# A change to a kernel

A Trainium2 kernel in Tile. Each change is traced through the code before it is run; then its result is given, and at the end why.

## The inputs

From the reference program:

~~~python
D_MODEL = 2048
BATCH = 1
SEQ = 256
DEPTH = 1
D_A = D_MODEL // 2
HEAD_SIZE = 64
N_HEADS_A = D_A // HEAD_SIZE
LORA_W = 64
LORA_A = 64
D_B = D_MODEL // 2
CONV_GROUPS = 16
CONV_WIDTH = 3
N_BRANCH = 2
RMS_EPS = 1e-6
GN_EPS = 64e-5
COLS_A = 3 * D_A + LORA_W + LORA_A
OFF_ZA = COLS_A
OFF_B = OFF_ZA + D_A
OFF_GATE = OFF_B + 4 * D_B
N_IN = OFF_GATE + N_BRANCH * D_MODEL
D_MIX = D_MODEL
D_HYENA = D_MIX // 2
D_ATTN = D_MIX - D_HYENA
N_DIFF_HEADS = 8
DIFF_HEAD_DIM = D_ATTN // (2 * N_DIFF_HEADS)
VAL_DIM = 2 * DIFF_HEAD_DIM
D_QK = 2 * N_DIFF_HEADS * DIFF_HEAD_DIM
D_IN = 3 * D_HYENA + 2 * D_QK + N_DIFF_HEADS * VAL_DIM
ROT_DIM = DIFF_HEAD_DIM // 4
ROPE_THETA = 500000.0
Q_BLOCK = 128
HYENA_ORDER = 2
SHORT_CONV = 3
FILTER_EMB = 33
FILTER_HIDDEN = 64
N_DIRS = 2
DECAY_TARGET = 1e-2
FAST_DECAY_PCT = 0.3
SLOW_DECAY_PCT = 1.5
MIN_DECAY = math.log(DECAY_TARGET) / SLOW_DECAY_PCT
MAX_DECAY = math.log(DECAY_TARGET) / FAST_DECAY_PCT
D_FF = 5632
LN_EPS = 1e-5
def setup_inputs(seed=0):
    out = dict(first_inputs(seed))
    for name, value in second_inputs(seed + 1).items():
        if name != "x":
            out[name + "_2"] = value
    return out
def setup_inputs(seed=0):
    import zlib
    import numpy as np
    out = dict(_drawn_inputs(seed))
    spreads = {}
    factors = {'ada_b': 3.705,
     'post_gain': 3.101,
     'w2': 3.316,
     'k_k': 8.0,
     'k_a': 3.841,
     'lnx_gain': 5.289,
     'lnx_bias': 8.0,
     'hyena_norm_g_2': 3.64,
     'lambda_q1_2': 4.078,
     'lambda_k1_2': 8.0,
     'lambda_k2_2': 8.0,
     'subln_g_2': 4.487,
     'ln2_b_2': 2.816,
     'ln3_b_2': 2.87}
    for name, (base, spread) in spreads.items():
        noise = np.random.default_rng([zlib.crc32(name.encode()), seed]).standard_normal(out[name].shape)
        drawn = base * np.exp(spread * noise) if base else spread * noise
        out[name] = __import__('jax').numpy.asarray(drawn.astype(out[name].dtype))
    for name, factor in factors.items():
        out[name] = (out[name] * factor).astype(out[name].dtype)
    return out
~~~

## The kernel

This version passes the check below. Parts that the changes do not touch are left out, as marked.

~~~python
import math
from contextlib import ExitStack
import numpy as np
import concourse.bass as bass
import concourse.tile as tile
from concourse import mybir
from concourse._compat import with_exitstack
F32 = mybir.dt.float32
F32R = mybir.dt.float32r
I32 = mybir.dt.int32
AF = mybir.ActivationFunctionType
ALU = mybir.AluOpType
AX = mybir.AxisListType
PSUM = bass.MemoryType.PSUM
DRAM = bass.MemoryType.DRAM
P = 128
D = 2048
T = 256
DA = 1024
DFF = 5632
NSLOT = 17
ALPHA = 2.0 ** 0.25
LAM_INIT = 0.8 - 0.6 * math.exp(0.0)
# ... lines 24 to 33 stand in the diff
    out = {}
    out["c_ident"] = np.eye(P, dtype=f)
    i = np.arange(P)
    q = np.arange(32)
    m = np.concatenate([q[:, None] < q[None, :], q[:, None] <= q[None, :]], axis=1)
    out["c_mask"] = np.tile(m, (4, 1)).astype(f)
    out["c_bd"] = ((i[:, None] // 64) == (i[None, :] // 64)).astype(f)
    sel = (i % 32 == 0).astype(f)
    out["c_sel"] = np.ascontiguousarray(sel[:, None])
    inv = 500000.0 ** (-np.arange(0, 16, 2) / 16.0)
    ang = np.arange(T)[:, None] * inv[None, :]
    cs = np.stack([np.cos(ang), np.sin(ang)], axis=1)
    out["c_rope"] = np.ascontiguousarray(
        cs.reshape(2, P, 2, 8).transpose(1, 0, 2, 3)
    ).astype(f)
# ... lines 49 to 55 left out
    deltas = np.abs(np.linspace(math.log(1e-2) / 1.5, math.log(1e-2) / 0.3, 1024))
# ... lines 57 to 67 left out
def block_kernel(ctx: ExitStack, tc: tile.TileContext, a: dict, y_out: bass.AP, dbg=None):
# ... lines 69 to 71 left out
    wp = ctx.enter_context(tc.tile_pool(name="wp", bufs=1))
    sp = ctx.enter_context(tc.tile_pool(name="sp", bufs=NSLOT))
    tp2 = ctx.enter_context(tc.tile_pool(name="tp2", bufs=1))
    mmp = ctx.enter_context(tc.tile_pool(name="mmp", bufs=4, space=PSUM))
    tpp = ctx.enter_context(tc.tile_pool(name="tpp", bufs=2, space=PSUM))
    dram = ctx.enter_context(tc.tile_pool(name="dram", bufs=1, space=DRAM))
    def dump(name, t):
        if dbg is not None and name in dbg:
            g_.dma_start(out=dbg[name], in_=t)
    def slot(shape, name, dt=F32):
        return sp.tile(shape, dt, tag="s", name=name)
    def big(name):
        return tp2.tile([P, 512], F32, tag="t2", bufs=3, name=name)
    def sml(name, n=256):
        return tp2.tile([P, n], F32, tag="t1", bufs=7, name=name)
    def evt(name, n=256):
        return tp2.tile([P, n], F32, tag="ev", bufs=4, name=name)
    def tiny(name, n=16):
        return tp2.tile([P, n], F32, tag="t0", bufs=8, name=name)
    turn = [0]
    def ps_tile(shape, name, tag=None):
        if tag is None:
            turn[0] ^= 1
            tag = turn[0]
        return tpp.tile(shape, F32, tag=("tp", "tq")[tag], name=name)
    def mm_tile(shape, name):
        return mmp.tile(shape, F32, tag="mm", name=name)
    def tt(out, x, y, op):
        return v_.tensor_tensor(out, x, y, op)
    def ts(out, x, s1, op0, s2=None, op1=None):
        if s2 is None:
            return v_.tensor_scalar(out, x, s1, None, op0)
        return v_.tensor_scalar(out, x, s1, s2, op0, op1)
    def stt(out, x, s, op0, y, op1):
        return v_.scalar_tensor_tensor(out, x, s, y, op0, op1)
    def act(out, x, f, **kw):
        return s_.activation(out, x, f, **kw)
    def split(x, hi, lo):
        act(hi, x, AF.Copy)
        tt(lo, x, hi.bitcast(F32), ALU.subtract)
    def cload(name, shape, src=None, eng=None):
# ... lines 113 to 135 stand in the diff
    sel = cload("c_sel", [P, 1])
    def packed(name, vecs, eng):
        rows = sum(ap.shape[0] for _, ap in vecs)
        assert rows <= P
        pk = sml(name, P)
        r = 0
        where = {}
        for key, ap in vecs:
            n = ap.shape[0]
            eng.dma_start(out=pk[r:r + n, :], in_=ap)
            where[key] = (r, n)
            r += n
        ps = ps_tile([P, P], name + "ps")
        te.transpose(ps[:, :rows], pk[:rows, :], ident[:rows, :rows])
# ... lines 150 to 172 left out
    def units(W, K, n0, nw):
        kr = 2048 // nw
        kh = kr // 2
        for k0 in range(0, K, kr):
            raw = wp.tile([P, 2048], F32, tag="raw", bufs=3, name="raw")
            rv = raw.rearrange("p (k n) -> p k n", n=nw)
            nc.sync.dma_start(
                out=rv,
                in_=W[k0 * P:(k0 + kr) * P, n0:n0 + nw].rearrange("(k p) n -> p k n", p=P),
            )
            for h in range(2):
                hi = wp.tile([P, 1024], F32R, tag="hi", bufs=3, name="hi")
                lo = wp.tile([P, 1024], F32R, tag="lo", bufs=3, name="lo")
                split(raw[:, h * 1024:(h + 1) * 1024], hi, lo)
                yield (
                    k0 + h * kh, kh,
                    hi.rearrange("p (k n) -> p k n", n=nw),
                    lo.rearrange("p (k n) -> p k n", n=nw),
                )
    def mm3(pt, x, hi, lo, t, kt, K):
        xh = x[:, 0, t * P:(t + 1) * P]
        xl = x[:, 1, t * P:(t + 1) * P]
# ... lines 195 to 201 stand in the diff
        while k < K:
            wide = first or (last and k + 6 >= K)
            n = min(6 if wide else 2, K - k)
            grp = [next(us) for _ in range(n // 2)]
            for seq in ([[0], [1]] if wide else [[0, 1]]):
                for k0, kh, hi, lo in grp:
                    for j in range(kh):
                        kt = k0 + j
                        x = xT(kt)
                        for t in seq:
                            mm3(pts[t], x, hi[:, j, :], lo[:, j, :], t, kt, K)
# ... lines 213 to 219 stand in the diff
            if kb and mid is not None:
                mid()
            for n in ns:
                for k0, kh, hi, lo in units(W[kb * P:ke * P], ke - kb, n * 512, 512):
                    for j in range(kh):
                        kt = kb + k0 + j
                        x = xT(kt)
                        for t in range(2):
# ... lines 228 to 234 stand in the diff
            for j in range(kh):
                kt = k0 + j
                x = xT(kt)
                te.matmul(pt, lhsT=hi[:, j, f * P:(f + 1) * P], rhs=x, start=kt == 0, stop=False)
                te.matmul(pt[:, 0, :], lhsT=lo[:, j, f * P:(f + 1) * P], rhs=x[:, 0, :],
# ... lines 240 to 254 stand in the diff
        return lambda kt: tiles[kt // 4][:, kt % 4]
    def put_T(src, dst, t):
        ps = ps_tile([P, 4, P], "putT")
        for i in range(4):
            te.transpose(ps[:, i, :], src[:, i * P:(i + 1) * P], ident)
        split(ps, dst[:, :, 0, t * P:(t + 1) * P], dst[:, :, 1, t * P:(t + 1) * P])
    def rsqrt(r, v, t):
        ts(r.bitcast(I32), v.bitcast(I32), 1, ALU.logical_shift_right)
        ts(r.bitcast(I32), r.bitcast(I32), -1, ALU.mult, 0x5F3759DF, ALU.add)
        for _ in range(3):
            tt(t, r, r, ALU.mult)
            stt(t, t, -0.5, ALU.mult, v, ALU.mult)
            stt(r, t, 1.5, ALU.add, r, ALU.mult)
    def rstd_of(out, ssum, scale, eps_):
# ... lines 269 to 273 left out
        ts(vt[:, :n], ssum, scale, ALU.mult, eps_, ALU.add)
# ... lines 275 to 285 left out
    def x_side():
# ... lines 287 to 290 left out
        for t in range(2):
# ... lines 292 to 295 left out
            for i in range(4):
                xs = big("xs")
                ts(xs, xn[t][:, i * 512:(i + 1) * 512], rs[:, t:t + 1], ALU.mult)
                ps = ps_tile([P, 4, P], "xT", 0)
# ... lines 300 to 305 left out
    def filter_side():
# ... lines 307 to 353 left out
        for o in range(2):
            oh = slice(o * 64, (o + 1) * 64)
            for ch in range(2):
                c5 = slice(ch * 512, (ch + 1) * 512)
# ... lines 358 to 360 left out
                for e in range(2):
                    for d in range(2):
# ... lines 363 to 365 left out
                        tt(ft[:, e, d, :], ps, dec[:, e, c5], ALU.mult)
                        if d == 1 and e == 0:
                            v_.memset(ft[0:1, e, 1, :], 0.0)
                        yield 0.6
                    tt(su[e], ft[:, e, 0, :], ft[:, e, 1, :], ALU.add)
                    tt(ft[:, e, 0, :], ft[:, e, 0, :], ft[:, e, 1, :], ALU.subtract)
                    yield 1.2
                for r in range(2):
                    ps = [ps_tile([P, 512], f"fk{e}", 0) for e in range(2)]
                    for e in range(2):
                        te.matmul(ps[e], lhsT=fwd_[:, e, r, :], rhs=ft[:, e, 0, :] if r else su[e],
                                  start=True, stop=True)
                    od = ft[:, r, 1, :]
                    act(od, ps[1], AF.Copy)
                    tt(K4[:, r, :], ps[0], od, ALU.add)
# ... lines 381 to 387 stand in the diff
            raw = wp.tile([P, 2048], F32, tag="raw", bufs=3, name="raw")
            rv = raw.rearrange("p (k n) -> p k n", n=512)
            nc.sync.dma_start(
                out=rv,
                in_=a["ada_w"][0, u * 512:(u + 1) * 512, n0:n0 + 512].rearrange("(k p) n -> p k n", p=P),
            )
            for g in range(4):
                te.matmul(pa[32 * g:32 * g + 32, :], lhsT=crep[:, u * 4 + g, :], rhs=rv[:, g, :],
                          start=u == 0, stop=u == 3)
            tick(ADA_SPARE)
        row = big("adarow")
        act(row, pa, AF.Copy)
        ps = ps_tile([P, 4], "adac", 1)
        for i in range(4):
            te.matmul(ps[:, i:i + 1], lhsT=row[:, i * P:(i + 1) * P], rhs=sel[:, 0:1], start=True, stop=True)
        return ps
    w_in = a["w_in"][0]
    def mixed(out, ps, m):
        s = evt("mixs")
        halves(s, ps)
        q = evt("mixq", 258)
# ... lines 409 to 414 stand in the diff
        return of(hT), w_in, 16, n0 + c * 512, 512, lambda f, ps: done(c * 4 + f, ps)
    pts0 = [mm_tile([P, 2, T], "pt") for _ in range(4)]
    us0 = units(w_in, 16, 0, 512)
    held = []
    def r0_products():
        while held:
            t_unit(pts0, of(hT), held.pop(0), 16, lambda f, ps: mixed(rm[:, f, :], ps, f))
    Gc = const.tile([P, 16], F32, name="Gc")
    Sc = const.tile([P, 16], F32, name="Sc")
    for n in range(4):
        c4 = slice(n * 4, n * 4 + 4)
        ps = ada_col(D + n * 512)
        tt(Gc[:, c4], ps, ad1[:, c4], ALU.add)
        tt(Gc[:, c4], Gc[:, c4], col["pre_gain"][:, c4], ALU.mult)
        r0_products()
# ... lines 430 to 436 stand in the diff
            ts(x, x, Gc[:, k:k + 1], ALU.mult, Sc[:, k:k + 1], ALU.add)
            split(x, hT[n][:, k % 4, 0, :], hT[n][:, k % 4, 1, :])
    for i in range(4):
        dump(f"hT{i}", hT[i].bitcast(F32))
    r0_products()
    def spectra_side():
        for (o, ch), K4 in K4s.items():
            nc.sync.dma_start(out=Kf[o, ch], in_=K4)
            yield 1.5
    col.update(packed("pk2", [
        ("conv_w", a["conv_w"][0].rearrange("w (r p) -> (w r) p", p=P)),
        ("hcw", a["hyena_conv_w_2"][0].rearrange("w (r p) -> (w r) p", p=P)),
        ("hcb", rows_of(a["hyena_conv_b_2"][0])),
    ], g_))
# ... lines 451 to 469 left out
    t_chunk(of(hT), w_in, 16, 3072, 128, lambda f, ps: mixed(xwa, ps, 24))
    def decay_side():
        dc.update({z: slot([P, 8, T], z) for z in ("Pd", "Pi", "Aa")})
        Pd, Pi, Aa = dc["Pd"], dc["Pi"], dc["Aa"]
        act(xwa[0:64, :], xwa[0:64, :], AF.Tanh)
        W = [slot([P, 8, T], f"W{i}") for i in range(2)]
        for j in range(8):
            js = slice(j * P, (j + 1) * P)
            pl = ps_tile([P, T], "pl", 0)
            te.matmul(pl, lhsT=lora[0:64, js], rhs=xwa[0:64, :], start=True, stop=True)
            act(W[0][:, j, :], pl, AF.Sigmoid, bias=col["w0"][:, j:j + 1])
            pA = ps_tile([P, T], "pA", 1)
            te.matmul(pA, lhsT=lora[64:128, js], rhs=xwa[64:128, :], start=True, stop=True)
            act(Aa[:, j, :], pA, AF.Sigmoid, bias=col["a0"][:, j:j + 1])
            yield 0.4
        e4 = 0.25 * math.exp(-0.5)
        st = slot([P, 8, T], "scan1")
        g_.memset(st, 0.0)
        for h in range(2):
            hs = slice(4 * h, 4 * h + 4)
            act(W[1][:, hs, :], W[0][:, hs, :], AF.Exp, scale=e4)
            act(W[0][:, hs, :], W[0][:, hs, :], AF.Exp, scale=-e4)
            for w, dst in ((W[0], Pd), (W[1], Pi)):
                wh = w[:, hs, :]
                act(wh, wh, AF.Square)
                act(wh, wh, AF.Square)
                w0_ = wh.rearrange("p j (c t) -> p (j c) t", t=32)[:, :, 0]
                s0_ = st[:, hs, :].rearrange("p j (c t) -> p (j c) t", t=32)[:, :, 0]
                v_.tensor_copy(s0_, w0_)
                v_.memset(w0_, 0.0)
                fl = [z.rearrange("p j t -> p (j t)") for z in (dst[:, hs, :], wh, st[:, hs, :])]
                v_.tensor_tensor_scan(fl[0], fl[1], fl[2], 0.0, ALU.mult, ALU.add)
                yield 1.4
            for j in range(4 * h, 4 * h + 4):
                z = sml("pinv")
                tt(z, Pd[:, j, :], Pi[:, j, :], ALU.mult)
                ts(z, z, -1.0, ALU.mult, 2.0, ALU.add)
                tt(Pi[:, j, :], Pi[:, j, :], z, ALU.mult)
                yield 0.9
            v_.tensor_copy(PC[:, hs, :], Pd[:, hs, :].rearrange("p j (c t) -> p j c t", t=32)[:, :, :, 31])
        dump("Pd", Pd)
        dump("Aa", Aa)
# ... lines 512 to 524 left out
    def k_side(hf):
# ... lines 526 to 530 left out
        AR.append(ar)
        pk = ps_tile([P, 4, 2, 2], "pnorm", 0)
        for g in range(4):
            j = 4 * hf + g
            sq = sml("ksq")
            act(sq, km[:, j, :], AF.Square, scale=col["k_k"][:, j:j + 1])
# ... lines 537 to 543 left out
        for g in range(4):
# ... lines 545 to 563 left out
            act(ka, Aa[:, j, :], AF.Identity, scale=col["k_a"][:, j:j + 1], bias=oka[:, j:j + 1])
# ... lines 565 to 567 left out
    def r_side(hf):
        for g in range(4):
            j = 4 * hf + g
            r = rm[:, j, :]
            tt(AR[hf][:, g, 1, :], r, dc["Pd"][:, j, :], ALU.mult)
            tt(r, r, km[:, j, :], ALU.mult)
            bdr = sml("bdr", 128)
            act(bdr, bd, AF.Copy, scale=col["r_k"][:, j:j + 1])
            pb = ps_tile([P, T], "pbon", 0)
            te.matmul(pb, lhsT=bdr, rhs=r, start=True, stop=True)
            act(r, pb, AF.Copy)
            yield 0.7
    def lr_side(hf):
        if not LR:
            LR["b"] = slot([P, 32, 64], "LRb")
            LR["k"] = slot([P, 32, 64], "LRk")
        for z in "bk":
            for m in range(2):
                ps = ps_tile([P, 8, 64], "plr", m)
                r = slice(64 * m, 64 * m + 64)
                for c in range(8):
                    for g in range(4):
                        te.matmul(
                            ps[32 * g:32 * g + 32, c, :].rearrange("p (a t) -> p a t", a=2),
                            lhsT=lt[z][r, 4 * hf + g, c * 32:c * 32 + 32],
                            rhs=AR[hf][r, g, :, c * 32:c * 32 + 32],
                            start=True, stop=True,
                        )
                o0 = hf * 16 + m * 8
                tt(LR[z][:, o0:o0 + 8, :], ps, mask.unsqueeze(1).to_broadcast([P, 8, 64]), ALU.mult)
                yield 0.7
    N = {}
    def nat_side(z, src):
        N[z] = slot([P, 8, 4, 64], "N" + z)
        for hf in range(2):
            yield from nat_half(src, N[z], hf)
    def bonus_side():
        for j in range(8):
            tt(rm[:, j, :], rm[:, j, :], vT[:, j, :], ALU.mult)
            yield 0.4
    sol = {}
    def solve_side():
        LX = slot([P, 2, 32, 32], "LX")
        Lp, X = LX[:, 0], LX[:, 1]
        TX = slot([P, 2, 1024], "TX")
        sol["S"] = TX[:, 0, :].rearrange("p (i j v) -> p i j v", i=2, j=8)
        sol["XT"] = XT = TX[:, 1, :].rearrange("p (c t) -> p c t", t=32)
        v_.transpose(Lp, LR["b"][:, :, 0:32].rearrange("p c t -> p t c"))
        g_.memset(X, 0.0)
        g_.memset(X.rearrange("p a b -> p (a b)")[:, 0:1024:33], 1.0)
        yield 1.2
        for t in range(1, 32):
            tm = TX[:, 0, 0:t * t].rearrange("p (j i) -> p j i", i=t)
            tt(tm, X[:, 0:t, 0:t].rearrange("p i j -> p j i"),
               Lp[:, t, 0:t].unsqueeze(1).to_broadcast([P, t, t]), ALU.mult)
            v_.tensor_reduce(X[:, t, 0:t], tm, AX.X, ALU.add)
            yield 0.2 + 0.0021 * t * t
        v_.transpose(XT.rearrange("p c t -> p t c"), X)
        yield 1.2
# ... lines 627 to 631 left out
    def by_m():
        hs = list(heads())
        return [hs[i * 4:i * 4 + 4] for i in range(4)]
    def chain_side():
        sol["Y"] = Y = slot([P, 8, 4, 64], "Y")
        Bn, Kn, Vn, XT = N["b"], N["k"], N["v"], sol["XT"]
        S = None
        for c in range(8):
            cs = slice(c * 32, c * 32 + 32)
            def cm(m):
                return (m // 2) * 16 + (m % 2) * 8 + c
            pz = [ps_tile([P, 2, 64], f"pz{i}", i) for i in range(2)]
            for hs in by_m():
                for m, g, hf, r, j, q in hs:
                    te.matmul(pz[m % 2][q, hf, :], lhsT=LR["k"][q, cm(m), 0:32], rhs=Vn[q, c, m, :],
                              start=True, stop=c == 0)
                if c:
                    for m, g, hf, r, j, q in hs:
                        te.matmul(pz[m % 2][q, hf, :], lhsT=AR[hf][r, g, 0, cs], rhs=S[r, j, :],
                                  start=False, stop=True)
# ... lines 652 to 664 stand in the diff
                for m, g, hf, r, j, q in heads():
                    te.matmul(pst[g][r, hf, :], lhsT=Kn[q, c, m, :], rhs=Vn[q, c, m, :], start=True, stop=False)
                    te.matmul(pst[g][r, hf, :], lhsT=Bn[q, c, m, :], rhs=U[q, m, :], start=False, stop=True)
                Sn = sol["S"][:, c % 2]
                pcb = PC[:, :, c].rearrange("p (h g) -> p h g", g=4)
                for g in range(4):
                    sg_ = Sn.rearrange("p (h g) v -> p h g v", g=4)[:, :, g, :]
                    if c:
                        so = S.rearrange("p (h g) v -> p h g v", g=4)[:, :, g, :]
                        tt(sg_, so, pst[g], ALU.add)
# ... lines 675 to 681 stand in the diff
                    te.matmul(py[m % 2][q, hf, :], lhsT=LR["k"][q, cm(m), 32:64], rhs=Vn[q, c, m, :],
                              start=True, stop=False)
                for m, g, hf, r, j, q in hs:
                    te.matmul(py[m % 2][q, hf, :], lhsT=LR["b"][q, cm(m), 32:64], rhs=U[q, m, :],
                              start=False, stop=c == 0)
                if c:
                    for m, g, hf, r, j, q in hs:
                        te.matmul(py[m % 2][q, hf, :], lhsT=AR[hf][r, g, 1, cs], rhs=S[r, j, :],
                                  start=False, stop=True)
# ... lines 691 to 697 stand in the diff
        Y = sol["Y"]
        Yv = Y.rearrange("p c m v -> p (c m) v")
        mu = tp2.tile([P, 32], F32, tag="gn", bufs=2, name="gmu")
        var = tp2.tile([P, 32], F32, tag="gn", bufs=2, name="gvar")
        ysq = slot([P, 32, 64], "ysq")
        for q in range(2):
            h = slice(16 * q, 16 * q + 16)
            v_.tensor_reduce(mu[:, h], Yv[:, h, :], AX.X, ALU.add)
            ts(mu[:, h], mu[:, h], 1.0 / 64, ALU.mult)
            yield 1.2
            tt(Yv[:, h, :], Yv[:, h, :], mu[:, h].unsqueeze(2).to_broadcast([P, 16, 64]), ALU.subtract)
            act(ysq[:, h, :], Yv[:, h, :], AF.Square)
            yield 1.1
            v_.tensor_reduce(var[:, h], ysq[:, h, :], AX.X, ALU.add)
            rstd_of(var[:, h], var[:, h], 1.0 / 64, GN_EPS)
# ... lines 713 to 715 left out
        for hf in range(2):
            ya = slot([P, 4, 2, T], f"yaT{hf}", F32R)
            yaT.append(ya)
            pss = []
            for cb in range(2):
# ... lines 721 to 724 left out
                pss.append(ps)
# ... lines 726 to 738 left out
    ybT = []
    def yb_side():
        for i in range(2):
            yb = slot([P, 4, 2, T], f"ybT{i}", F32R)
            ybT.append(yb)
            for g in range(4):
                split(bg[:, 4 * i + g, :], yb[:, g, 0, :], yb[:, g, 1, :])
                yield 0.4
        for i in range(2):
            dump(f"ybT{i}", ybT[i].bitcast(F32))
    gpl = []
    def gate_side():
        gp = slot([P, D], "gp")
        gpl.append(gp)
        def load(n, u):
            raw = wp.tile([P, 2048], F32, tag="raw", bufs=3, name="raw")
            rv = raw.rearrange("p (k n) -> p k n", n=512)
            n0 = 2 * D + n * 512
            nc.sync.dma_start(
                out=rv, in_=a["ada_w"][0, u * 512:(u + 1) * 512, n0:n0 + 512].rearrange("(k p) n -> p k n", p=P))
            return rv
        for n in range(4):
# ... lines 761 to 774 stand in the diff
            g_.dma_start(out=pg, in_=a["post_gain"][0, c5].partition_broadcast(P))
            ps = ps_tile([P, 512], "pgate")
            te.matmul(ps, lhsT=ones, rhs=gp[:, c5], start=True, stop=True)
# ... lines 778 to 803 stand in the diff
        s = evt("hbs")
        halves(s, ps)
        tt(u[:, 2:258], s, cg[:, j, :], ALU.mult)
        y = evt("cy")
        act(y, u[:, 2:258], AF.Copy, scale=col["conv_w"][:, 16 + j:17 + j])
# ... lines 809 to 821 stand in the diff
        for n in range(4):
            nat_chunk(of(hT), w_in, 16, base + n * 512,
                      lambda t, ps, n=n: act(dst[t][:, n * 512:(n + 1) * 512], ps, AF.Sigmoid))
    sgb = [slot([P, D], f"sgb{t}") for t in range(2)]
    gate_chunks(10368, sgb)
    za = slot([P, 8, T], "za")
    def za_done(j, ps):
        s = evt("zs")
        halves(s, ps)
# ... lines 831 to 852 stand in the diff
    for t in range(2):
        g_.dma_start(out=xr[t], in_=a["x"][0, t * P:(t + 1) * P, :])
    x1 = [slot([P, D], f"x1_{t}") for t in range(2)]
    x1T = xtiles("x1T")
    oss = const.tile([P, 2, 4], F32, name="oss")
    def wo_done(t, ps, n):
        c5 = slice(n * 512, (n + 1) * 512)
        jk = big("ojunk")
        act(jk, ps, AF.Square, accum_out=oss[:, t, n:n + 1])
        tt(x1[t][:, c5], ps, gp[:, c5], ALU.mult)
        if n == 3:
            rt = tiny("ort", 1)
            v_.tensor_reduce(rt, oss[:, t, :], AX.X, ALU.add)
            rstd_of(rt, rt, 1.0 / D, RMS_EPS)
# ... lines 867 to 870 left out
    for n in range(4):
        nat_chunk(of(mT), a["w_out"][0], 16, n * 512, lambda t, ps, n=n: wo_done(t, ps, n), last=n == 3)
    for t in range(2):
        dump(f"x1_{t}", x1[t])
    if dbg is not None and "stop1" in dbg:
# ... lines 876 to 881 left out
    def layer_norm_tail(t, res, stats, gb, nxt, last_out=None):
# ... lines 883 to 886 left out
        for i in range(4):
# ... lines 888 to 892 left out
            if last_out is not None:
# ... lines 894 to 896 left out
        if last_out is None:
            act(res[t], res[t], AF.Copy, scale=ALPHA)
    def ffn(xT, res, wg, wu, wd, key, nxt, last_out=None):
        hTs = []
        for c in range(DFF // 512):
# ... lines 902 to 905 left out
            nat_chunk(of(xT), wg, 16, c * 512, g_done, first=c == 0)
            ht = slot([P, 4, 2, T], f"hT_{key}{c}", F32R)
            hTs.append(ht)
# ... lines 909 to 911 left out
            nat_chunk(of(xT), wu, 16, c * 512, u_done)
        stats = const.tile([P, 2, 4, 6], F32, name="st_" + key)
        def d_done(t, ps, n):
            c5 = slice(n * 512, (n + 1) * 512)
            stt(res[t][:, c5], ps, 0.5, ALU.mult, res[t][:, c5], ALU.add)
            v_.bn_stats(stats[:, t, n, :], res[t][:, c5])
# ... lines 918 to 920 left out
        for n in range(4):
            nat_chunk(of(hTs), wd, DFF // P, n * 512, lambda t, ps, n=n: d_done(t, ps, n), last=n == 3)
# ... lines 923 to 929 left out
    for t in range(2):
        act(x1[t], x1[t], AF.Copy, scale=ALPHA)
    x2T_ = lazy("x2T")
    ffn(x1T, x1, a["ffn1_w_gate_2"][0], a["ffn1_w_up_2"][0], a["ffn1_w_down_2"][0], "ln1", x2T_)
    x2T, x2 = x2T_(), x1
    for i in range(4):
        dump(f"x2T{i}", x2T[i].bitcast(F32))
    w_in2 = a["w_in_2"][0]
    hv = [slot([P, 8, T], nm) for nm in ("hv", "hg1", "hg2")]
    def hy_done(z, j, ps):
        u = evt("hu", 258)
        g_.memset(u[:, 0:1], 0.0)
        g_.memset(u[:, 257:258], 0.0)
        s = u[:, 1:257]
        halves(s, ps)
        dst = hv[z][:, j, :]
        cw, jj = col["hcw"], 8 * z + j
# ... lines 947 to 952 stand in the diff
    g_.dma_start(out=hyx[:, 512:1024], in_=a["c_inv"].rearrange("p e r f -> p (e r f)"))
    un = hyx[:, 1024:2048].rearrange("p (e n) -> p e n", e=2)
    def hyena_side(o, h):
        K4 = slot([P, 4, 512], f"K4{o}{h}")
        g_.dma_start(out=K4, in_=Kf[o, h])
        for e in range(2):
            ps = ps_tile([P, 4, P], "toN", 0)
            for i in range(4):
                te.transpose(ps[:, i, :], hv[0][:, h * 4 + i, e::2], ident)
            act(un[:, e, :], ps.rearrange("p a b -> p (a b)"), AF.Copy)
        yield 0.5
        PM = slot([P, 4, 512], f"PM{o}{h}")
        for r in range(2):
            pe = [ps_tile([P, 512], f"hU{e}", 0) for e in range(2)]
# ... lines 967 to 1003 left out
    def hyena_norm():
        ya = [slot([P, 4, 2, T], f"yT2_{i}", F32R) for i in range(2)]
        pr = ps_tile([P, 2], "hrms", 0)
        for t in range(2):
            for j in range(8):
                sq = sml("hsq", P)
                act(sq, hv[0][:, j, t * P:(t + 1) * P], AF.Square)
                te.matmul(pr[:, t:t + 1], lhsT=sq, rhs=ones[:, 0:1], start=j == 0, stop=j == 7)
            yield 0.3
        R = tiny("hr", 2)
        rstd_of(R, pr, 1.0 / DA, LN_EPS)
        yield 0.8
        pb = ps_tile([P, T], "hrb", 0)
        for t in range(2):
            te.matmul(pb[:, t * P:(t + 1) * P], lhsT=R[:, t:t + 1].to_broadcast([P, P]), rhs=ident,
                      start=True, stop=True)
        hr = sml("hrs")
        act(hr, pb, AF.Copy)
        for j in range(8):
            w = sml("hyw")
            stt(w, hv[0][:, j, :], col["hng"][:, j:j + 1], ALU.mult, hr, ALU.mult)
            split(w, ya[j // 4][:, j % 4, 0, :], ya[j // 4][:, j % 4, 1, :])
            yield 0.8
        yT2.extend(ya)
        for i in range(2):
            dump(f"yT2_{i}", ya[i].bitcast(F32))
# ... lines 1030 to 1045 left out
        sinb = rope[:, t, 1, :].unsqueeze(1).to_broadcast([P, 8, 8])
        rp = sml("rp", 128).rearrange("p (i h d) -> p i h d", i=2, h=8)
        r1, r2 = rp[:, 0], rp[:, 1]
        x1_, x2_ = x[:, :, 0:8], x[:, :, 8:16]
        tt(r1, x2_, sinb, ALU.mult)
        tt(r2, x1_, sinb, ALU.mult)
        tt(x1_, x1_, cosb, ALU.mult)
        tt(x1_, x1_, r1, ALU.subtract)
        tt(x2_, x2_, cosb, ALU.mult)
        tt(x2_, x2_, r2, ALU.add)
    def qk_done(t, ps, i, h):
        x = big("qn")
        act(x, ps, AF.Copy)
        roped(x.rearrange("p (h d) -> p h d", d=64), t)
        pt = ps_tile([P, 4, P], "qkT", 1)
# ... lines 1061 to 1066 stand in the diff
    def score_side(hs):
        if not wT:
            wT.extend(slot([P, 8, 2, P], f"wT{t}") for t in range(2))
        for h in hs:
            for t in range(2):
                mx = tiny("mx", 2)
                e = big("ex").rearrange("p (m k) -> p m k", m=2)
                sm = tiny("sme", 2)
                for m in range(2):
                    r = slice(64 * m, 64 * m + 64)
                    pS = ps_tile([P, T], "pS", 1)
                    te.matmul(pS, lhsT=qkT[0][r, h, t * P:(t + 1) * P], rhs=qkT[1][r, h, :], start=True, stop=True)
                    v_.tensor_reduce(mx[:, m:m + 1], pS, AX.X, ALU.max)
                    ts(mx[:, m:m + 1], mx[:, m:m + 1], -0.125, ALU.mult)
                    act(e[:, m, :], pS, AF.Exp, scale=0.125, bias=mx[:, m:m + 1], accum_out=sm[:, m:m + 1])
                yield 0.8
                v_.reciprocal(sm, sm)
                tt(sm[:, 1:2], sm[:, 1:2], nlam, ALU.mult)
                ts(e[:, 0, :], e[:, 0, :], sm[:, 0:1], ALU.mult)
                stt(e[:, 0, :], e[:, 1, :], sm[:, 1:2], ALU.mult, e[:, 0, :], ALU.add)
                pw = ps_tile([P, 2, P], "pw", 1)
                for k in range(2):
                    te.transpose(pw[:, k, :], e[:, 0, k * P:(k + 1) * P], ident)
                act(wT[t][:, h], pw, AF.Copy)
                yield 0.8
    vn = []
    def attend_side():
        for hh in range(2):
            yb = slot([P, 4, 2, T], f"yT2_{2 + hh}", F32R)
            yT2.append(yb)
            for t in range(2):
                po = ps_tile([P, 4, P], "po", 1)
                for i in range(4):
                    h = hh * 4 + i
                    for k in range(2):
                        te.matmul(po[:, i, :], lhsT=wT[t][:, h, k, :], rhs=vn[0][:, k, h * P:(h + 1) * P],
                                  start=k == 0, stop=k == 1)
                xv = big("ao").rearrange("p (h d) -> p h d", d=P)
                act(xv, po, AF.Copy)
                f = big("aof")
                fv = f.rearrange("p (h d) -> p h d", d=P)
                sh = tiny("ash", 4)
                for i in range(4):
                    act(fv[:, i, :], xv[:, i, :], AF.Square, accum_out=sh[:, i:i + 1])
                rstd_of(sh, sh, 1.0 / P, LN_EPS)
                yield 1.0
                tt(xv, xv, sh.unsqueeze(2).to_broadcast([P, 4, P]), ALU.mult)
                ps = ps_tile([P, 4, P], "aoT", 1)
                for k in range(4):
                    te.transpose(ps[:, k, :], xv[:, k, :], ident)
                act(fv, ps, AF.Copy, scale=sub8)
                split(fv, yb[:, :, 0, t * P:(t + 1) * P], yb[:, :, 1, t * P:(t + 1) * P])
                yield 1.4
# ... lines 1120 to 1150 stand in the diff
        c5 = slice(n * 512, (n + 1) * 512)
        tt(x2[t][:, c5], ps, x2[t][:, c5], ALU.add)
        v_.bn_stats(st2[:, t, n, :], x2[t][:, c5])
        if n == 3:
            layer_norm_tail(t, x2, st2, gb2, x3T_())
    gb2 = ln_consts("ln2")
    nat_pair(of(yT2), a["w_out_2"][0], 16, 8, (0, 1), wo2_done, mid=flush)
    for n in range(2, 4):
        nat_chunk(of(yT2), a["w_out_2"][0], 16, n * 512, lambda t, ps, n=n: wo2_done(t, ps, n), last=n == 3)
    x3T = x3T_()
    for i in range(4):
        dump(f"x3T{i}", x3T[i].bitcast(F32))
    ffn(x3T, x2, a["ffn2_w_gate_2"][0], a["ffn2_w_up_2"][0], a["ffn2_w_down_2"][0], "ln3",
        lambda: None, last_out=y_out)
_INS = [
    "x", "c", "ada_w", "ada_b", "pre_gain", "post_gain", "w_in", "mu_shift", "w0", "w2", "a0", "a2",
    "k_k", "k_a", "r_k", "lnx_gain", "lnx_bias", "conv_w", "p_a", "p_b", "w_out", "ffn1_w_gate_2",
# ... lines 1168 to 1188 left out
~~~

## The check

Each version is built for the chip and then run in the instruction-level simulator with its race detector on. The run must end, and the outputs must be finite and agree with the reference within bounds. A version can fail by a data race, a semaphore race, a deadlock, NaN or inf, wrong values, a read of memory that it has not written, or a refusal by the build. The simulator fills memory that was never written with NaN and refuses most reads of bytes that still belong to an earlier tile. Tile gives a tile its slot at its first write; tiles of one tag take their slots in the order in which the code first writes them, while other ready work may be reordered; a deadlock over slots is found when the kernel is built.

## Change 1, to the kernel above

~~~diff
--- before.py
+++ after.py
@@ -24,10 +24,7 @@
 RMS_EPS = 1e-6
 GN_EPS = 64e-5
 LN_EPS = 1e-5
-NAT_SPARE = 1.2
-T_SPARE = 0.9
-ADA_SPARE = 1.6
-HY_SPARE = 1.0
+ADA_SPARE = 1.2
 MAGIC = 1.5 * 2.0 ** 23
 def constants():
     f = np.float32
@@ -113,23 +110,40 @@
         t = const.tile(shape, F32, name=name)
         (eng or nc.sync).dma_start(out=t, in_=a[name] if src is None else src)
         return t
-    sides = []
+    lanes = [[], []]
     credit = [0.0]
-    def tick(us):
-        credit[0] = min(credit[0] + us, 2.0)
-        while sides and credit[0] > 0:
-            c = next(sides[0], None)
-            if c is None:
-                sides.pop(0)
-            else:
-                credit[0] -= c
+    SPARE = 1.35
+    def side(lane, *gens):
+        lanes[lane] += gens
+    def charge(us):
+        credit[0] -= us
+    def tick(scale=1):
+        credit[0] = min(credit[0] + SPARE * scale, SPARE)
+        ready = [0, 1]
+        while credit[0] > 0 and ready:
+            for q in list(ready):
+                c = None
+                while lanes[q] and c is None:
+                    c = next(lanes[q][0], None)
+                    if c is None:
+                        lanes[q].pop(0)
+                if c is None:
+                    ready.remove(q)
+                    continue
+                credit[0] -= abs(c)
+                if c < 0:
+                    ready.remove(q)
+                if credit[0] <= 0:
+                    break
     def flush(upto=None):
-        while sides:
-            g = sides.pop(0)
-            for _ in g:
-                pass
-            if g is upto:
-                return
+        for q in lanes:
+            if upto is None or upto in q:
+                while q:
+                    g = q.pop(0)
+                    for _ in g:
+                        pass
+                    if g is upto:
+                        return
     crow = sml("crow", P)[0:16, :]
     nc.sync.dma_start(out=crow, in_=a["c"].rearrange("o (r p) -> (o r) p", p=P))
     ident = cload("c_ident", [P, P])
@@ -195,7 +209,7 @@
         te.matmul(pt, lhsT=xh, rhs=hi, start=kt == 0, stop=False)
         te.matmul(pt, lhsT=xh, rhs=lo, start=False, stop=False)
         te.matmul(pt, lhsT=xl, rhs=hi, start=False, stop=kt == K - 1)
-    def nat_chunk(xT, W, K, n0, done, first=False, last=False, spare=NAT_SPARE):
+    def nat_chunk(xT, W, K, n0, done, first=False, last=False):
         pts = [mm_tile([P, 512], "pn") for _ in range(2)]
         us = units(W, K, n0, 512)
         k = 0
@@ -213,7 +227,7 @@
                             if kt == K - 1:
                                 done(t, pts[t])
             k += n
-            tick(spare * (n // 2))
+            tick(n // 2)
     def nat_pair(xT, W, K, Kh, ns, done, mid=None):
         pts = {n: [mm_tile([P, 512], "pn") for _ in range(2)] for n in ns}
         for kb, ke in ((0, Kh), (Kh, K)):
@@ -228,7 +242,7 @@
                             mm3(pts[n][t], x, hi[:, j, :], lo[:, j, :], t, kt, K)
                             if kt == K - 1:
                                 done(t, pts[n][t], n)
-                    tick(NAT_SPARE)
+                    tick()
     def t_unit(pts, xT, unit, K, done):
         k0, kh, hi, lo = unit
         for f, pt in enumerate(pts):
@@ -240,15 +254,16 @@
                           start=False, stop=kt == K - 1)
             if k0 + kh == K:
                 done(f, pt)
-    def t_chunk(xT, W, K, n0, nw, done, spare=T_SPARE):
+    def t_chunk(xT, W, K, n0, nw, done):
         pts = [mm_tile([P, 2, T], "pt") for _ in range(nw // P)]
         for unit in units(W, K, n0, nw):
             t_unit(pts, xT, unit, K, done)
-            tick(spare)
+            tick()
     def halves(out, ps):
         t = evt("hsum")
         act(t, ps[:, 1, :], AF.Copy)
         tt(out, ps[:, 0, :], t, ALU.add)
+        charge(0.4)
     def xtiles(name):
         return [slot([P, 4, 2, T], f"{name}{i}", F32R) for i in range(4)]
     def of(tiles):
@@ -381,7 +396,7 @@
                     tt(K4[:, 2 + r, :], ps[0], od, ALU.subtract)
                     yield 1.2
     xsd = x_side()
-    sides += [xsd, filter_side()]
+    side(0, xsd, filter_side())
     def ada_col(n0):
         pa = ps_tile([P, 512], "pada", 1)
         for u in range(4):
@@ -409,6 +424,7 @@
         g_.memset(q[:, 0:1], 0.0)
         act(q[:, 1:257], s, AF.Copy, scale=col["mu"][:, m:m + 1])
         stt(out, s, omu[:, m:m + 1], ALU.mult, q[:, 0:256], ALU.add)
+        charge(0.4)
     hT = xtiles("hT")
     rm = slot([P, 8, T], "rm")
     def part(n0, done, c):
@@ -430,7 +446,7 @@
         held += [next(us0) for _ in range(2)]
         ps = ada_col(n * 512)
         tt(Sc[:, c4], ps, col["ada_shift"][:, c4], ALU.add)
-        if n == 0 and xsd in sides:
+        if n == 0:
             flush(xsd)
         for k in range(4 * n, 4 * n + 4):
             x = xraw[k // 8][:, k % 8, :]
@@ -652,13 +668,13 @@
             Z = sml("Z").rearrange("p (h m v) -> p h m v", h=2, m=2)
             for i in range(2):
                 v_.tensor_copy(Z[:, :, i, :], pz[i])
-            yield 1.0
+            yield -0.4
             pu = ps_tile([P, 4, 64], "pu", 0)
             for m, g, hf, r, j, q in heads():
                 te.matmul(pu[q, m, :], lhsT=XT[q, cm(m), :], rhs=Z[q, hf, m % 2, :], start=True, stop=True)
             U = sml("U").rearrange("p (m v) -> p m v", m=4)
             v_.tensor_copy(U, pu)
-            yield 1.0
+            yield -0.35
             Sn = None
             if c < 7:
                 pst = [ps_tile([P, 2, 64], f"pst{g}", g % 2) for g in range(4)]
@@ -675,7 +691,7 @@
                     else:
                         v_.tensor_copy(sg_, pst[g])
                 tt(Sn, Sn, PC[:, :, c].unsqueeze(2).to_broadcast([P, 8, 64]), ALU.mult)
-                yield 1.6
+                yield -1.4
             py = [ps_tile([P, 2, 64], f"py{i}", i) for i in range(2)]
             for hs in by_m():
                 for m, g, hf, r, j, q in hs:
@@ -691,7 +707,7 @@
             for i in range(2):
                 act(Y[:, c, i::2, :], py[i], AF.Copy)
             S = Sn
-            yield 0.8
+            yield 0.1
         dump("Y", Y)
     yaT = []
     def norm_side():
@@ -761,14 +777,14 @@
             c5 = slice(n * 512, (n + 1) * 512)
             for u in range(4):
                 rv = load(n, u)
-                yield 1.0
+                yield -0.01
                 for g in range(4):
                     k = u * 4 + g
                     if k:
                         stt(gp[:, c5], rv[:, g, :], ccol[:, k:k + 1], ALU.mult, gp[:, c5], ALU.add)
                     else:
                         ts(gp[:, c5], rv[:, g, :], ccol[:, 0:1], ALU.mult)
-                yield 2.0
+                yield -2.65
             gb_ = big("gateb")
             g_.dma_start(out=gb_, in_=adab[2 * D + n * 512:2 * D + (n + 1) * 512].partition_broadcast(P))
             pg = big("postg")
@@ -778,26 +794,27 @@
             tt(gb_, gb_, ps, ALU.add)
             tt(gp[:, c5], gb_, pg, ALU.mult)
             yield 1.2
-    sides += [spectra_side(), decay_side()]
+    side(0, spectra_side(), decay_side())
     t_chunk(*part(0, lambda j, ps: mixed(rm[:, j, :], ps, j), 1))
     km = slot([P, 8, T], "km")
     for c in range(2):
         t_chunk(*part(1024, lambda j, ps: mixed(km[:, j, :], ps, 8 + j), c))
-        sides += [k_side(c), r_side(c), lr_side(c)]
+        side(0, k_side(c), r_side(c), lr_side(c))
     def bk_side():
         yield from nat_side("b", lt["b"])
         yield from nat_side("k", lt["k"])
-    sides.append(bk_side())
+    side(0, bk_side())
     vT = slot([P, 8, T], "vT")
     for c in range(2):
         t_chunk(*part(2048, lambda j, ps: mixed(vT[:, j, :], ps, 16 + j), c))
-    sides += [nat_side("v", vT), bonus_side(), solve_side(), chain_side(), gate_side()]
+    side(0, nat_side("v", vT), bonus_side(), solve_side(), chain_side())
+    side(1, gate_side())
     bg = slot([P, 8, T], "bg")
     for c in range(2):
-        t_chunk(*part(4224, lambda j, ps: halves(bg[:, j, :], ps), c), spare=1.1)
+        t_chunk(*part(4224, lambda j, ps: halves(bg[:, j, :], ps), c))
     cg = slot([P, 8, T], "cg")
     for c in range(2):
-        t_chunk(*part(5248, lambda j, ps: halves(cg[:, j, :], ps), c), spare=1.1)
+        t_chunk(*part(5248, lambda j, ps: halves(cg[:, j, :], ps), c))
     def hb_done(j, ps):
         u = evt("u", 258)
         g_.memset(u[:, 0:2], 0.0)
@@ -809,13 +826,15 @@
         stt(y, u[:, 1:257], col["conv_w"][:, 8 + j:9 + j], ALU.mult, y, ALU.add)
         stt(y, u[:, 0:256], col["conv_w"][:, j:j + 1], ALU.mult, y, ALU.add)
         tt(bg[:, j, :], bg[:, j, :], y, ALU.mult)
+        charge(1.4)
     def zb_done(j, ps):
         s = evt("zbs")
         halves(s, ps)
         act(s, s, AF.Silu)
         tt(bg[:, j, :], s, bg[:, j, :], ALU.mult)
+        charge(0.35)
     for c in range(2):
-        t_chunk(*part(6272, hb_done, c), spare=0.5)
+        t_chunk(*part(6272, hb_done, c))
     for c in range(2):
         t_chunk(*part(7296, zb_done, c))
     def gate_chunks(base, dst):
@@ -831,22 +850,22 @@
         act(za[:, j, :], s, AF.Silu)
     for c in range(2):
         t_chunk(*part(3200, za_done, c))
-    sides += [norm_side(), yb_side()]
-    yb_gen = sides[-1]
+    side(0, norm_side())
+    side(1, yb_side())
     sga = [slot([P, D], f"sga{t}") for t in range(2)]
     gate_chunks(8320, sga)
-    if yb_gen in sides:
-        flush(yb_gen)
+    flush()
     mT = xtiles("mT")
     for n in range(4):
         c5 = slice(n * 512, (n + 1) * 512)
         nat_chunk(of(yaT), a["p_a"][0], 8, n * 512,
-                  lambda t, ps, c5=c5: tt(sga[t][:, c5], sga[t][:, c5], ps, ALU.mult), spare=0.8)
+                  lambda t, ps, c5=c5: (tt(sga[t][:, c5], sga[t][:, c5], ps, ALU.mult), charge(0.6)))
         def pb_done(t, ps, c5=c5, n=n):
             tt(sgb[t][:, c5], sgb[t][:, c5], ps, ALU.mult)
             tt(sga[t][:, c5], sga[t][:, c5], sgb[t][:, c5], ALU.add)
             put_T(sga[t][:, c5], mT[n], t)
-        nat_chunk(of(ybT), a["p_b"][0], 8, n * 512, pb_done, spare=0.8)
+            charge(1.9)
+        nat_chunk(of(ybT), a["p_b"][0], 8, n * 512, pb_done)
     flush()
     gp = gpl[0]
     xr = [slot([P, D], f"xr{t}") for t in range(2)]
@@ -947,6 +966,7 @@
         act(dst, s, AF.Identity, scale=cw[:, 24 + jj:25 + jj], bias=col["hcb"][:, jj:jj + 1])
         stt(dst, u[:, 0:256], cw[:, jj:jj + 1], ALU.mult, dst, ALU.add)
         stt(dst, u[:, 2:258], cw[:, 48 + jj:49 + jj], ALU.mult, dst, ALU.add)
+        charge(0.8)
     hyx = slot([P, 2048], "hyx")
     fwd, cinv = [hyx[:, i * 512:(i + 1) * 512].rearrange("p (e r f) -> p e r f", e=2, r=2) for i in range(2)]
     g_.dma_start(out=hyx[:, 0:512], in_=a["c_fwd"].rearrange("p e r f -> p (e r f)"))
@@ -1061,6 +1081,7 @@
         for k in range(4):
             te.transpose(pt[:, k, :], x[:, k * P:(k + 1) * P], ident)
         act(qkT[i][:, h * 4:h * 4 + 4, t * P:(t + 1) * P], pt, AF.Copy)
+        charge(0.7)
     def qk_chunk(i, h, **kw):
         nat_chunk(of(x2T), w_in2, 16, 3072 + i * 1024 + h * 512, lambda t, ps: qk_done(t, ps, i, h), **kw)
     wT = []
@@ -1120,31 +1141,31 @@
         for i in range(2, 4):
             dump(f"yT2_{i}", yT2[i].bitcast(F32))
     def hy_chunk(z, h):
-        t_chunk(of(x2T), w_in2, 16, z * 1024 + h * 512, 512, lambda f, ps: hy_done(z, 4 * h + f, ps), spare=HY_SPARE)
+        t_chunk(of(x2T), w_in2, 16, z * 1024 + h * 512, 512, lambda f, ps: hy_done(z, 4 * h + f, ps))
     qk_chunk(0, 0, first=True)
     hy_chunk(0, 0)
     hy_chunk(1, 0)
-    sides.append(hyena_side(0, 0))
+    side(0, hyena_side(0, 0))
     hy_chunk(2, 0)
-    sides.append(hyena_side(1, 0))
+    side(0, hyena_side(1, 0))
     qk_chunk(1, 0)
-    sides.append(score_side(range(4)))
+    side(1, score_side(range(4)))
     hy_chunk(0, 1)
     hy_chunk(1, 1)
-    sides.append(hyena_side(0, 1))
+    side(0, hyena_side(0, 1))
     hy_chunk(2, 1)
-    sides.append(hyena_side(1, 1))
+    side(0, hyena_side(1, 1))
     qk_chunk(0, 1)
     qk_chunk(1, 1)
-    sides += [hyena_norm(), score_side(range(4, 8))]
-    nsd = sides[-2]
+    nsd = hyena_norm()
+    side(0, nsd)
+    side(1, score_side(range(4, 8)))
     vn.append(slot([P, 2, 1024], "vn"))
     for h in range(2):
         nat_chunk(of(x2T), w_in2, 16, 5120 + h * 512,
                   lambda t, ps, h=h: act(vn[0][:, t, h * 512:(h + 1) * 512], ps, AF.Copy))
-    sides.append(attend_side())
-    if nsd in sides:
-        flush(nsd)
+    side(1, attend_side())
+    flush(nsd)
     st2 = const.tile([P, 2, 4, 6], F32, name="st_ln2")
     x3T_ = lazy("x3T")
     def wo2_done(t, ps, n):
~~~

### Trace

1. Hunks in order.
 - Constants: the `*_SPARE` values go, and `ADA_SPARE` becomes 1.2.
 - `sides` becomes `lanes = [[], []]`, with new `side`, `charge`, `tick` and `flush`.
 - `nat_chunk` and `t_chunk` lose `spare`, and `nat_pair` calls `tick()` without `NAT_SPARE`; `halves`, `mixed` and several done-callbacks gain `charge`.
 - `x_side` and `filter_side` go to lane 0; `flush(xsd)` is no longer guarded by membership.
 - Chain and gate yields change, some to negative values.
 - Lane 0 takes spectra, decay, k, r, lr, nat, bonus, solve, chain, norm and hyena. Lane 1 takes gate, yb, score and attend.
 - `flush(yb_gen)` becomes `flush()`.
 - No instruction operand, shape or semaphore changes. Only the trace order changes, and with it the order of first writes in tags "s", "raw", "t1", "t2", "t0", "tp" and "tq".

2. Does `tick` terminate? First trip: credit 1.35, ready [0, 1]. An empty lane leaves `c is None` and `ready.remove(q)` runs; a negative yield also removes its lane; a positive yield lowers credit. With both lanes empty, `ready` empties and the loop ends. `ADA_SPARE` is now a scale: 1.2 × 1.35 = 1.62, capped at 1.35. Legal.

3. Does any call still pass `spare`? Every printed call with that argument is edited, and `nat_chunk` still takes `first` and `last`. `flush(xsd)` with xsd already gone finds `upto in q` false in both lanes and does nothing, so dropping the guard is harmless.

4. Does a lane-1 generator read data not yet produced?
 - `gate_side` reads `ada_w`, `ccol` and `ones`, none of them made by lane 0.
 - `yb_side` reads `bg` after all `zb_done` calls have been traced.
 - `score_side(range(4))` is queued after `qk_chunk(0, 0)` and `qk_chunk(1, 0)`; the second range follows the h = 1 chunks.
 - `attend_side` appends yT2 entries 2 and 3. No tick lies between `side(1, attend_side())` and `flush(nsd)`, so `yT2.extend(ya)` in `hyena_norm` comes first.
 - `flush()` before the `p_a` chunks fills `yaT`, `ybT` and `gpl`.
 Data order holds.

5. Can tiles held across a yield exhaust a small tag? Gate holds one "raw" of 3 across `yield -0.01`. Chain's U is one "t1" of 7. Score holds one "t2" of 3, attend two. Chain's PSUM tiles are copied out before each yield. Tile orders conflicting accesses. The hyena lines that might hold a "t2" tile are left out. No fault shown here.

6. Now tag "s", `bufs=NSLOT`, 17. Formerly `gate_side` was queued behind `chain_side`, so `gp` was first written after chain had finished. Now `side(1, gate_side())` makes `ts(gp[:, c5], ...)` run a few ticks into the bg chunks. `gp` is read until `wo_done`, so it holds a slot throughout. What else is live when `sgb` is first written?
 - hT is 4 (read until `gate_chunks(8320, sgb...)`'s sga counterpart); rm is 1, carrying the bonus on to the norm (that read is left out).
 - AR is 2, if `ar` is a slot (its allocation is left out, and its 2048 floats suit one).
 - LRb and LRk are 2; Nb, Nk and Nv are 3; TX is 1; bg is 1.
 - cg has gone after `hb_done`, and vT after bonus.
 That is 14. Y makes 15, sgb0 and sgb1 make 17: exactly the old peak. With gp it is 18.

7. So is chain finished, or at least Y written, before sgb1 in the new trace? A 512-wide chunk has 4 raws × 2 = 8 ticks, or 10.8 credit. Charges per chunk: bg and cg 4 × 0.4 = 1.6; hb 4 × 1.8 = 7.2; zb 4 × 0.75 = 3.0. Two chunks of each give 18.4 + 18.4 + 7.2 + 15.6 = 59.6. The first sgb chunk's last group adds up to about 10. About 70 credit is available up to sgb1's first write.

8. Lane 0 must spend, before Y: Nv (cost left out), bonus 8 × 0.4 = 3.2, solve 31 × 0.2 + 0.0021 × 10416 + 2.4 = 30.5, then chain trip c = 0, about 2.2. That is 36 plus Nv plus backlog. For the backlog, printed costs before bg are spectra 6, decay 3.2 + 2 × (2.8 + 3.6) = 16, r 5.6 and lr 5.6, together 33, plus two k_sides and four nat halves (left out). The budget from the rm chunk through vT is 5 × (10.8 − 3.2) = 38, so some backlog is probable.

9. Lane 1 takes its share. With lane 0 steps of 0.7: tick 1 spends 0.7, 0.01, 0.7; the next spends 0.7 and 2.65, leaving credit near −2.1, and the following tick does nothing. Roughly half goes to gate. Early solve steps of 0.2 to 0.4 leave gate more than half. Only late steps, t ≥ 24 at 1.41 or more, spend the whole credit first and starve lane 1. Gate's total is 4 × (4 × 2.66 + 1.2) = 47.4. With no backlog the sum is about 38 + 26 = 64, just under 70; a backlog of about 6 or more already puts Y's first write after sgb1's.

10. What happens then? Tiles of one tag are first written in code order: sgb0, sgb1, then Y. Live after solve frees LX: hT 4, rm 1, AR 2, LR 2, N 3, TX 1, gp 1, bg 1, sgb 2 = 17. Y needs an eighteenth slot. AR, LR, N and TX are released only by chain, which needs Y for its output. hT is released after za and sga, whose slots come later in the order. bg waits for `ybT`, gp for x1, sgb for sga. Each release waits on a tile behind Y, so reordering other ready work cannot break the cycle.

11. Case Y before sgb1: sgb1 waits for the rest of chain, which needs no new "s" slot, so it may get through. Three later sgb chunks would then pile up undrained `pn` tiles against the 4 "mm" slots, a further risk.

12. The norm phase: hT 4, gp 1, sgb 2, sga 2, Y, rm, za, bg, yaT 2, ybT 2 = at most 17, because `yb_side` now overlaps `norm_side`. It fits if ysq is released by then.

13. Weighing: no value or ordering fault shows, since Tile derives the waits. The serious new fact is `gp` holding a slot during solve and chain, turning a peak of exactly 17 into 18. Whether the cycle closes rests on step costs partly left out, but the estimate puts Y after sgb1. The forecast is a slot deadlock found at the build, with moderate confidence.

Verdict before the run: it deadlocks (chance of passing: 40 in 100).

### Result

The version deadlocked.

~~~text
DeadlockException: Deadlock detected!
Tile Y_5076 (needed by I-5266, InstActivation from kernel.py::105) is waiting for a slot of tag 's' of pool 'sp' (bufs=17); all of that tag's slots are held by AR0_1667, AR1_2335, LRb_2135, LRk_2136, Nb_3171, Nk_3354, Nv_3495, TX_4047, bg_2457, gp_2537, hT0_113, hT1_114, hT2_115, hT3_116, rm_117, sgb0_4583, sgb1_4584.
Tile pz0_5504 (needed by I-5506, InstMatmult from kernel.py::662) is waiting for a slot of tag 'tp' of pool 'tpp' (bufs=2); all of that tag's slots are held by py0_5232, py0_5450.
Tile pz1_5505 (needed by I-5514, InstMatmult from kernel.py::662) is waiting for a slot of tag 'tq' of pool 'tpp' (bufs=2); all of that tag's slots are held by py1_5233, py1_5451.
Tile hi_6145 (needed by I-6147, InstActivation from kernel.py::105) is waiting for a slot of tag 'hi' (without tag= or offset=, a tile's tag is its name) of pool 'wp' (bufs=3); all of that tag's slots are held by hi_5934, hi_6043, hi_6084.
Tile pt_5931 (needed by I-5950, InstMatmult from kernel.py::252) is waiting for a slot of tag 'mm' of pool 'mmp' (bufs=4); all of that tag's slots are held by pt_5427, pt_5928, pt_5929, pt_5930.
Tile zs_5882 (needed by I-5885, InstTensorTensor from kernel.py::97) is waiting for a slot of tag 'ev' of pool 'tp2' (bufs=4); all of that tag's slots are held by hsum_5883, zs_5855, zs_5864, zs_5873.
Tile raw_6530 (needed by I-6531, InstDMACopy from kernel.py::193) is waiting for a slot of tag 'raw' (without tag= or offset=, a tile's tag is its name) of pool 'wp' (bufs=3); all of that tag's slots are held by raw_6082, raw_6254, raw_6356.
If the tiles on a line above must be live at the same time, raise bufs= for their tag or give some of them another tag.
  line 1206, in kernel: with tile.TileContext(nc) as tc:
~~~

## Trying a fix

Steps 6 to 10 found it. The first line lists 17 holders of tag 's', `gp_2537`, `sgb0_4583` and `sgb1_4584` among them, while `Y_5076` waits. `side(1, gate_side())` set it off. Tracing the chain before `gate_chunks(10368, sgb)` puts Y ahead of both and keeps the gate's early start.

~~~diff
--- before.py
+++ after.py
@@ -808,5 +808,6 @@
     for c in range(2):
         t_chunk(*part(2048, lambda j, ps: mixed(vT[:, j, :], ps, 16 + j), c))
-    side(0, nat_side("v", vT), bonus_side(), solve_side(), chain_side())
+    chn = chain_side()
+    side(0, nat_side("v", vT), bonus_side(), solve_side(), chn)
     side(1, gate_side())
     bg = slot([P, 8, T], "bg")
@@ -842,4 +843,5 @@
             nat_chunk(of(hT), w_in, 16, base + n * 512,
                       lambda t, ps, n=n: act(dst[t][:, n * 512:(n + 1) * 512], ps, AF.Sigmoid))
+    flush(chn)
     sgb = [slot([P, D], f"sgb{t}") for t in range(2)]
     gate_chunks(10368, sgb)
~~~

Y is now the sixteenth live slot, sgb0 the seventeenth, and sgb1 waits only for the chain, which needs no further slot. Everything traced before the flush is unchanged. The norm phase counts at most 17 once ysq is released, so it fits. The remaining risks are tiles held in left-out lines of norm and hyena, which now interleave with lane 1. Those weigh less than the cycle removed. Chance of passing: 76 in 100.

The patched version passed the check.

The run confirms that tracing the chain ahead of the sgb tiles cures the deadlock, and that tag 's' still fits in the norm phase; the patched version was not run on a chip. It gives up spreading the rest of lane 0, up to the end of the chain, over the chunks from `gate_chunks(10368, sgb)` on. It does not show whether stopping the flush right after Y's first write would do. No other printed place is shown to need the same mend.

## Why change 1 failed

The rule, from the statement of Tile under the check, is that a tile takes its slot at its first write and the tiles of one tag are served in code order. A tile whose write would release others must therefore not stand behind tiles that fill the tag and cannot be released before that write.

Before the change, `gate_side()` followed `chain_side()` in the one list `sides`, so gp took its slot only after the chain was traced.

On a chip. The build stops while the instructions are being ordered, so no program exists and nothing reaches a chip.

The trace in hindsight. Step 10 decided it: its 17 holders are exactly the message's, with Y as the eighteenth.

Two steps have false words. Step 9 says that only solve steps of 1.41 or more spend the whole credit first. A tick may begin with less than 1.35: in its own example the credit of about −2.1 becomes about 0.64 two ticks later, and a lane 0 step of 0.7 spends it all before lane 1 is reached. Step 6 says "`gate_chunks(8320, sgb...)`"; the calls are `gate_chunks(10368, sgb)` and `gate_chunks(8320, sga)`. Its count of 14 holds.

Steps 7 and 9 recount correctly to 59.6 and about 47.4. Steps 8 and 9 rested on left-out costs (k_side, the nat halves, Nv) and on a guessed 26 for gate. The result settles that doubt: sgb1 came before Y. The numbering of the b and k tiles of N after bg bears out step 8's backlog.

Step 6 guessed that AR takes two slots, and the message confirms it. In step 11's case the rest of the chain would still be spread over the chunks; the patched version traces it whole before sgb's first write. Step 12's norm phase, not reached in the failing version, built and ran in the patched version, with gate and yb still in lane 1.

To carry over. When a generator is moved to run beside another, count the slots of every shared tag with its long-lived tile added, at the first write of each tile that the other generator needs in order to release its inputs.
